# A change to a kernel

A Trainium2 kernel in raw Bass. Each change is traced through the code before it is run; then its result is given, and at the end why.

## The inputs

From the reference program:

~~~python
D_MODEL = 1024
BATCH = 1
SEQ = 512
DEPTH = 2
N_META = 16
MLA_HEADS = 8
Q_LORA = 384
KV_LORA = 256
QK_NOPE = 64
QK_ROPE = 32
V_HEAD = 64
ROPE_THETA = 10000.0
Q_BLOCK = 128
HG_HEADS = 4
HG_KDIM = 128
HG_VDIM = 128
HG_CHUNK = 64
D_FF = 2816
EPS = 1e-6
NEG_BIG = -1e30
F_MIN = 1e-20
MLA_WIDTH = MLA_HEADS * V_HEAD
HG_FWIDTH = HG_HEADS * HG_KDIM
HG_WIDTH = HG_HEADS * HG_VDIM
IN_SPLITS = (Q_LORA, KV_LORA, QK_ROPE, HG_FWIDTH, HG_FWIDTH, HG_WIDTH, HG_WIDTH, D_MODEL, D_MODEL)
D_IN = sum(IN_SPLITS)
DEPTH_2 = 1
SSM_WIDTH = D_MODEL // 2
SSM_GROUP = 16
SSM_GROUPS = SSM_WIDTH // SSM_GROUP
SSM_STATE = 64
N_HEADS = 8
HEAD_DIM = 64
ATTN_WIDTH = N_HEADS * HEAD_DIM
KV_DIM = HEAD_DIM
IDX_HEADS = 4
IDX_DIM = 64
INDEX_TOPK = 256
N_BRANCH = 2
D_FF_2 = -(-8 * D_MODEL // (3 * 256)) * 256
RMS_EPS = 1e-6
DT_MIN = 1e-3
DT_MAX = 1e-1
IN_SIZES = (SSM_WIDTH, ATTN_WIDTH, KV_DIM, KV_DIM, IDX_HEADS * IDX_DIM, IDX_DIM, IDX_HEADS, N_BRANCH * D_MODEL)
def setup_inputs(seed=0):
    out = dict(first_inputs(seed))
    for name, value in second_inputs(seed + 1).items():
        if name != "x":
            out[name + "_2"] = value
    return out
def setup_inputs(seed=0):
    import zlib
    import numpy as np
    out = dict(_drawn_inputs(seed))
    spreads = {}
    factors = {'ffn1_norm': 3.308,
     'mix_norm': 3.058,
     'q_norm': 8.0,
     'kv_norm': 8.0,
     'hg_lb_raw': 2.827,
     'hg_norm': 4.759,
     'ffn2_norm': 3.972,
     'norm1_g_2': 4.723,
     'A_re_2': 64.0,
     'A_im_2': 36.392,
     'log_dt_2': 36.976,
     'B_re_2': 51.296,
     'B_im_2': 51.168,
     'C_re_2': 51.352,
     'C_im_2': 51.816,
     'b_glu_2': 44.317,
     'q_norm_g_2': 8.0,
     'k_norm_g_2': 8.0,
     'idx_k_norm_g_2': 7.672,
     'norm2_g_2': 3.569}
    for name, (base, spread) in spreads.items():
        noise = np.random.default_rng([zlib.crc32(name.encode()), seed]).standard_normal(out[name].shape)
        drawn = base * np.exp(spread * noise) if base else spread * noise
        out[name] = __import__('jax').numpy.asarray(drawn.astype(out[name].dtype))
    for name, factor in factors.items():
        out[name] = (out[name] * factor).astype(out[name].dtype)
    return out
~~~

## The kernel

This version passes the check below. Parts that the changes do not touch are left out, as marked.

~~~python
from contextlib import ExitStack
import itertools
import numpy as np
import concourse.bass as bass
from concourse import mybir
F32 = mybir.dt.float32
F32R = mybir.dt.float32r
I32 = mybir.dt.int32
ALU = mybir.AluOpType
ACT = mybir.ActivationFunctionType
AX = mybir.AxisListType.X
P = 128
D = 1024
KD = D // P
N_META, SEQ = 16, 512
T1 = N_META + SEQ
DEPTH = 2
# ... lines 18 to 20 left out
QLORA, KVLORA = 384, 256
KQ, KKV = QLORA // P, KVLORA // P
QK = NOPE + ROPE
HG = 4
DFF = 2816
FT = DFF // P
SEGS = (8, 8, 6)
# ... lines 28 to 34 left out
U_F1 = 0
# ... lines 36 to 41 left out
U_WO = U_PROJ + 16
U_F2 = U_WO + KD
# ... lines 44 to 51 left out
U_F3 = U_WO2 + KD
# ... lines 53 to 57 left out
SPL, PAIRS = 4, 2
# ... lines 59 to 67 left out
C_PH = C_KIDX + CH + 1
C_EPS = C_PH + 6
NCONST = C_EPS + 4
V_GAIN = 0
V_LAYER = 72
V_D, V_BG, V_QG, V_KG, V_IG = 92, 96, 100, 101, 102
NVEC = 104
# ... lines 75 to 88 left out
def build(nc, a, out):
    with ExitStack() as ctx:
        place = [16512]
        def at(name, shape, dt=F32, offset=None):
            n = int(np.prod(shape[1:])) * 4
            o = place[0] if offset is None else offset
            if offset is None:
                place[0] += -(-n // 32) * 32
            return nc.alloc_sbuf_tensor_at(name, list(shape), dt, offset=o)
        hT = at("hT", [P, KD, T1])
        xh = at("xh", [P, KD, T1], F32R)
        xl = at("xl", [P, KD, T1], F32R)
        gat = at("gat", [P, 2 * KD * T1], F32, place[0] - 2 * KD * T1 * 4)
        wo_ = place[0]
        raw = at("raw", [P, SPL, KD * P])
        wl = at("wl", [P, SPL, KD * P], F32R, wo_)
        wh = at("wh", [P, SPL, KD * P], F32R)
        oa = place[0]
        ah = at("ah", [P, KD, T1], F32R)
        al = at("al", [P, KD, T1], F32R)
# ... lines 109 to 114 left out
        rstd = at("rstd", [P, T1])
        con = at("con", [P, NCONST])
        vec = at("vec", [P, NVEC])
# ... lines 118 to 120 left out
        gcur = at("gcur", [P, 4 * KD])
# ... lines 122 to 134 left out
        negt = at("negt", [P, 1280])
# ... lines 136 to 141 stand in the diff
            return con[:, o:o + n]
# ... lines 143 to 146 left out
        aux45 = ctx.enter_context(nc.psum_tensor("aux45", [P, 2, 512], F32))
        aux67 = ctx.enter_context(nc.psum_tensor("aux67", [P, 2, 512], F32))
        sb = [pair[i][:, 1, :] for i in range(2)]
        bank = [aux45[:, 0, :], aux45[:, 1, :], aux67[:, 0, :], aux67[:, 1, :]]
        raw_loaded = [ctx.enter_context(nc.semaphore(f"raw_loaded{i}")) for i in range(SPL)]
# ... lines 152 to 158 stand in the diff
                  "u_perm u_out u_in s5_par tab_ok wt_done wt_copied mk_done mk_copied toep_in x_done z_ok zs_done st_ok "
# ... lines 160 to 164 left out
        def landed(l, k, i=0):
            return ((B2 // SPL + k // SPL if l is None else l * (LAYER // SPL) + k // SPL) + i + 1) * 16
        def U(l, k, i=0):
            return (B2 + k if l is None else l * LAYER + k) + i * 4
        def apart(eng):
            eng.sem_inc(S["apart"], 1)
        def halves(ap, th):
            return ap.rearrange("p (a t) -> p a t", a=2)
        def psum_pair(k, th):
            if 2 * th == SEQ:
                return halves(pair[k % PAIRS][:, 0, :], th)
            return pair[k % PAIRS][:, :, 0:th]
        def tm(i, n=T1):
            return tmp[:, i * T1:i * T1 + n]
        GS, US, A32, SG, SQ, SQA = range(6)
# ... lines 180 to 183 left out
        NORMS = 5
        TILES = KD + KQ + KKV + KD + KD
# ... lines 186 to 231 left out
        negm = [negt[:, 64 * i * (i + 1):64 * (i + 1) * (i + 2)] for i in range(4)]
# ... lines 233 to 238 stand in the diff
                self.tiles = [(k, kt, kk) for k, kt in units for kk in range(kt)]
# ... lines 240 to 295 left out
            def at(self, n):
                return self.first + n // HEADS, n % HEADS
# ... lines 298 to 315 left out
        def _(sp):
            def load(l, k, src, kt, i=0):
                sp.wait_ge(S["gemm_done"], U(l, k, i) + 1)
                apart(sp)
                sp.dma_start(raw[:, k % SPL, 0:kt * P].rearrange("p (k m) -> p k m", k=kt), src).then_inc(raw_loaded[k % SPL], 16)
            def cols(w, l, k0, kt, c0):
                if l is None:
                    v = w[k0 * P:(k0 + kt) * P, :].rearrange("(k p) m -> p k m", p=P)
# ... lines 324 to 338 stand in the diff
                            load(l, k + j, cols(down, l, f0, nf, j * P + i * (4 * P)), nf, i)
                    k += KD
                    f0 += nf
            def tiles(l, ub, w, n, kt, c0=0):
                with sp.Fori(0, n // 4) as i:
# ... lines 344 to 350 stand in the diff
                for j in range(6):
                    load(l, U_UQ + j, cols(a["w_uq"], l, 0, KQ, j * P), KQ)
# ... lines 353 to 355 left out
                for n, sec in enumerate((0, 3, 1, 2)):
                    for j in range(4):
                        load(l, U_HG + 4 * n + j, cols(a["w_in"], l, 0, KD, h0 + sec * 512 + j * P), KD)
                tiles(l, U_GATE, a["w_in"], 2 * KD, KD, h0 + 2048)
# ... lines 360 to 366 stand in the diff
            tiles(None, U_GLU, a["w_glu_2"], 4, 4)
# ... lines 368 to 378 stand in the diff
                nc.gpsimd.tensor_tensor(wl[:, k % SPL, 0:n], raw[:, k % SPL, 0:n], wh[:, k % SPL, 0:n].bitcast(F32),
                                        ALU.subtract).then_inc(S["split_done"], 1)
            def run(l, k, kts, turns):
# ... lines 382 to 391 stand in the diff
                    else:
                        run(l, k, [KD] * 4, nf // 2)
# ... lines 394 to 400 stand in the diff
                    split(l, U_UQ + j, KQ)
                run(l, U_UKV, [KKV] * 4, 2)
                run(l, U_HG, [KD] * 4, 4)
                run(l, U_GATE, [KD] * 4, 4)
# ... lines 405 to 411 stand in the diff
                    pool.wait_ge(S["coef_ok"], 1)
                for tab, na, nb, xr, xi, kn in ((WW[b % 2], 0, 1, Dr, Di, CH), (EE[b % 2], 2, 3, Cr, Ci, CH + 1)):
                    if b >= 2:
                        pool.wait_ge(S["mk_done" if kn == CH else "y_done"], b - 1)
                    for g0, n in ((0, 8),) if kn == CH else ((0, 4), (4, 4)):
# ... lines 417 to 425 left out
                        add = nc.gpsimd.tensor_tensor(part, part, t, ALU.add)
# ... lines 427 to 455 left out
            for g in range(EARLY + 5, 16):
                split(None, U_GATE2 + g, KD)
# ... lines 458 to 464 stand in the diff
                whole = part is None
                part = range(kt) if whole else part
                if part[0] == 0:
                    pe.wait_ge(S["split_hi"], U(l, k, i) + 1)
                    pe.wait_ge(S["evacuated"], U(l, k, i) + (PAIRS if alone else 1))
# ... lines 470 to 472 left out
                def term(kk, n):
# ... lines 474 to 476 left out
                    wk, first, last = w[:, s, kk * P:(kk + 1) * P], kk == 0 and n == 0, kk == kt - 1 and n == 2
# ... lines 478 to 498 left out
                if part[-1] == kt - 1:
                    mm.then_inc(S["gemm_done"], 1)
            def norm_sum(t, T, pa=aux45, sq=SQA):
                pe.wait_ge(S["consts_in"], 16)
# ... lines 503 to 507 left out
            def norm_sum_2(pa, sq, last):
                for n, x in enumerate((sq, last)):
                    pe.wait_ge(*((S["sq_ok"], KD - 1), (S["sq_act"], KD))[n])
# ... lines 511 to 517 stand in the diff
                    peel = 0
                    if g == 0:
                        peel = 1
                        for j in range(4):
                            gemm(l, k + j, KD, (xh, xl), th,
# ... lines 523 to 530 stand in the diff
                            gemm(l, k + j, nf, (ah, al), th, i,
                                 ready=(lambda kk, f0=f0: (S["a_ready"], fi * FT + f0 + kk + 1)) if j == 0 else None)
                    k += KD
                    f0 += nf
# ... lines 535 to 543 left out
            def attention(A, lhs_q, rhs_k, v_of, mask_of, between=None, after=None, tail=None):
# ... lines 545 to 571 left out
                def turn(n):
                    i, h = A.at(n)
                    st, sz = tt[i]
                    pe.wait_ge(sm["p_done"], n + 1)
                    apart(pe)
                    round_free()
                    for x, c in enumerate(A.chunks[n]):
                        ks, kn = tt[c]
                        mm = nc.tensor.transpose(A.turned(n, x, kn, sz), pbuf[n % 2][0:sz, ks:ks + kn], ident[0:sz, 0:sz])
                    mm.then_inc(sm["pt_done"], 1)
# ... lines 582 to 620 left out
            def v_turns(src, base):
                for i, (st, sz) in enumerate(TT1):
# ... lines 623 to 626 left out
                        mm = nc.tensor.transpose(bank[2 + i % 2][0:sz, j * 128:(j + 1) * 128], src(j, st, sz), ident)
# ... lines 628 to 634 stand in the diff
                         sums=((norm_sum, (xb + KD, T1)),) if j == 0 else None)
                    if j == KQ:
# ... lines 637 to 641 left out
                def rotate(u, pa=aux45, src=SG):
                    pe.wait_ge(S["evacuated"], U(l, u) + 1 + PAIRS)
# ... lines 644 to 721 left out
                for h in range(HG):
                    for x in range(2):
                        gemm(l, U_PROJ + 2 * h + x, 4, (ah[:, 0:4, :], al[:, 0:4, :]), T // 2, t0=t0,
                             ready=(lambda kk: (S["yo_ready"], l * 8 + kk + 1)) if h == x == 0 else None)
                        if x == 0 and 1 <= h < HG - 1:
# ... lines 727 to 733 stand in the diff
                pe.wait_ge(S["n2_sq"], j + 1)
                if j >= 1:
                    pe.wait_ge(S["n2_rms"], j)
                nc.tensor.matmul(bank[2], bd64, tm(SQ, SEQ), start=True, stop=True).then_inc(S["n2_ss"], 1)
# ... lines 738 to 828 left out
            def more2(n, slot):
                for k, kt, kk in PLAN2.parts[n][slot]:
                    if k < U_GLU:
                        xs = (xh, xl)
                    elif k < U_PROJ2:
                        xs = (ah, al)
                        pe.wait_ge(S["gl_ready"], kk + 1)
                    else:
                        xs = (ah[:, 4:8, :], al[:, 4:8, :])
                        pe.wait_ge(S["yo_ready"], DEPTH * 8 + kk + 1)
                    gemm(None, k, kt, xs, th, part=(kk,))
            pe.wait_ge(S["y_sb"], 4)
            attention(at2, lambda h, st, sz: q2[64 * (h % 2):64 * (h % 2) + 64, h // 2, st:st + sz],
                      lambda h, c0, c1: kk2[64 * (h % 2):64 * (h % 2) + 64, c0:c1],
                      lambda x, kn, h: vtk[0:kn, x, 0:64], mask2, lambda n: more2(n, 0), lambda n: more2(n, 1),
# ... lines 844 to 850 stand in the diff
            for m in range(KD):
                act.dma_start(hT[:, m, :], a["h_in"][m * P:(m + 1) * P, :]).then_inc(h_in[m], 16)
            act.wait_ge(S["warm"], 1)
            nc.scalar.activation(nmx[:, 0:1], nmx[:, 0:1], ACT.Square)
            def hi(l, k, i, n):
                act.wait_ge(raw_loaded[k % SPL], landed(l, k, i))
                nc.scalar.activation(wh[:, k % SPL, 0:n], raw[:, k % SPL, 0:n], ACT.Copy).then_inc(S["split_hi"], 1)
            def ahead(l, k, i=0, turns=1):
                kts = KT2 if l is None else KT1 + KT1[:AHEAD]
                if k + AHEAD < len(kts):
                    first = 0 if turns > 1 else 4 * i if isinstance(i, int) else 0
                    n = {kts[k + AHEAD + first + 4 * t] for t in range(turns)}
                    assert len(n) == 1
                    hi(l, k + AHEAD, i, P * n.pop())
            def prep(src, gain, hi, T, sq=SQ):
                nc.scalar.activation(tm(sq, T), src, ACT.Square)
                nc.scalar.activation(hi, src, ACT.Copy, scale=gain).then_inc(S["norm_act"], 1)
# ... lines 868 to 871 left out
            def units(l, k, n):
# ... lines 873 to 894 stand in the diff
                    if g == len(SEGS) - 1:
                        last(l, k, nrm, gain, T)
                    elif hook is not None:
                        for m in range(KD):
                            ahead(l, k + m)
                            hook(g, m)
                    else:
                        units(l, k, KD)
                    k += KD
                    f0 += nf
            def residual(l, ub, nrm, gain, T):
                for m in range(KD):
                    act.wait_ge(S["evacuated"], U(l, ub + m) + 1 + PAIRS)
                    prep(hT[:, m, T1 - T:T1], gain(m), xh[:, m, 0:T], T)
                    ahead(l, ub + m)
                rms(nrm, T, D, rstd)
# ... lines 911 to 923 left out
            def store(l, ub, nrm, gain, T):
# ... lines 925 to 928 left out
            def gate(l, ub, g, T, sets):
# ... lines 930 to 966 left out
            for m in range(KD):
# ... lines 968 to 971 left out
                if m == 2:
                    act.dma_start(con[:, :], a["shape_consts"]).then_inc(S["consts_in"], 16)
# ... lines 974 to 979 left out
            act.wait_ge(S["consts_in"], 16)
            rms(0, T1, D, rstd)
# ... lines 982 to 988 stand in the diff
                    ahead(l, U_C + j)
                rms(nb + 1, T1, QLORA, rstd_q, aux45, 1, QK ** -0.5)
                rms(nb + 2, T1, KVLORA, rstd_kv, aux67)
                for j in range(1 + 6 + 8):
                    ahead(l, U_C + 5 + j)
                    if j == 6:
                        act.wait_ge(S["rope_ready"], 3 * l + 1)
                        nc.scalar.activation(kT[64:96, :, :], tm(ROPED[0])[64:96, :].unsqueeze(1).broadcast_to([ROPE, HEADS, T1]),
                                             ACT.Copy).then_inc(S["rope_copied"], 1)
# ... lines 998 to 1039 left out
                def hg_rms(h):
                    act.wait_ge(S["hgss"], l * HG + h + 1)
                    nc.scalar.activation(halves(tm(HRMS[h % 2]), T1), (aux45, aux67)[h % 2][:, :, 0:T1 // 2], ACT.Sqrt,
                                         scale=1.0 / 128, bias=eps[:, 0:1]).then_inc(S["hgrms"], 1)
# ... lines 1044 to 1051 left out
                for h in range(HG):
                    act.wait_ge(S["yb_in"], l * HG + h + 1)
                    nc.scalar.activation(ah[:, 4 + h, :], tm(A32), ACT.Copy).then_inc(S["ybhi"], 1)
# ... lines 1055 to 1058 left out
                    if h < HG - 2:
                        hg_rms(h + 2)
# ... lines 1061 to 1067 stand in the diff
                        act.dma_start(dst.rearrange("p g c -> p (g c)"), a[name]).then_inc(S["s5_par"], 16)
                    act.wait_ge(S["s5v_in"], 16)
# ... lines 1070 to 1073 left out
                if (g, m) == (1, 4):
                    act.wait_ge(S["s5_pre"], 2)
                    nc.scalar.activation(PT.rearrange("p n g k -> p (n g k)"), ANG, ACT.Sin, scale=TWO_PI_IN).then_inc(S["act_step"], 1)
# ... lines 1077 to 1127 left out
            def angles(b):
                act.wait_ge(S["s5_pre"], 3 + b)
                nc.scalar.activation(tmp[:, 0:512], tmp[:, 0:512], ACT.Sin, scale=-TWO_PI_IN, bias=con[:, C_PH + 5:C_PH + 6])
                nc.scalar.activation(tmp[:, 512:1024], tmp[:, 512:1024], ACT.Sin,
                                     scale=con[:, C_PH + 4:C_PH + 5]).then_inc(S["act_step"], 1)
# ... lines 1133 to 1182 left out
            def s5_out(n):
# ... lines 1184 to 1211 left out
                if 0 <= j < 4:
                    act.wait_ge(S["gl_in"], 4 + j + 1)
                    nc.scalar.activation(ah[:, 4 + j, 0:SEQ], glu[j], ACT.Copy, scale=0.5).then_inc(S["gl_hi"], 1)
# ... lines 1215 to 1219 left out
            for j in range(4):
                nc.scalar.activation(ah[:, j, 0:SEQ], oT[:, j, 0:SEQ], ACT.Copy).then_inc(S["oth"], 1)
            ahead(None, U_PROJ2 + 6)
# ... lines 1223 to 1229 stand in the diff
            step = Seq(dve, S["dve_step"])
            v = nc.vector
            def evac(l, k, dst, scale, th, i=0, alone=False):
                dve.wait_ge(S["gemm_done"], U(l, k, i) + 1 + SPL)
                v.tensor_tensor(halves(dst, th), psum_pair(0 if alone else k, th), halves(scale, th), ALU.mult).then_inc(S["evacuated"], 1)
            def evac_tanh(k, dst, gate):
                dve.wait_ge(S["gemm_done"], U(None, k) + 1 + SPL)
                v.scalar_tensor_tensor(dst, gate, 1.0, psum_pair(k, SEQ // 2).rearrange("p a t -> p (a t)"), ALU.add, ALU.mult).then_inc(S["evacuated"], 1)
# ... lines 1238 to 1253 left out
            def residual(l, ub, factor, t0, nrm, gain, T):
                for m in range(KD):
                    add_residual(l, ub + m, m, factor, T)
                    prep(t0 + m, hT[:, m, T1 - T:T1], gain(m), xh[:, m, 0:T], xl[:, m, 0:T], T, m == 0)
                inv_rms(nrm, T, rstd)
            def residual_twice(l, ub, factor, t0, gain, T):
# ... lines 1260 to 1273 left out
                for m in range(KD):
                    add_residual(l, ub + m, m, factor, T)
# ... lines 1276 to 1297 stand in the diff
                            add_residual(l, k + m, m, factor, T)
                            hook(g, m)
                    elif g < len(SEGS) - 1:
                        with dve.Fori(0, KD // 4) as i:
                            for j in range(4):
                                add_residual(l, k + j, i * 4 + j, factor, T, i)
                    else:
                        last(k)
                    k += KD
                    f0 += nf
            def gate(l, ub, g, T, sets, scale):
# ... lines 1309 to 1315 left out
            def merged(l, ub, gates, T, m0):
                def lo(m):
                    dve.wait_ge(S["mhi_done"], m0 + m + 1)
                    v.tensor_tensor(ml[:, m, 0:T], tm(MB[m % 2], T), mh[:, m, 0:T].bitcast(F32), ALU.subtract).then_inc(S["m_ready"], 1)
# ... lines 1320 to 1328 left out
                    v.tensor_tensor(buf, buf, gates[:, m, :], ALU.add).then_inc(S["m_done"], 1)
# ... lines 1330 to 1414 left out
            dve.wait_ge(S["consts_in"], 16)
# ... lines 1416 to 1420 left out
            for l in range(DEPTH):
                nb, xb = 1 + l * NORMS, KD + l * TILES
                th = T1 // 2
                v.tensor_copy(pcur[:, :], lpar[:, bass.ds(l, 1), :].rearrange("p l n -> p (l n)"))
                v.tensor_copy(gcur[:, 0:3 * KD], vec[:, bass.ds(l * 24, 24)])
# ... lines 1426 to 1432 stand in the diff
                    if j == KQ - 1:
                        dve.wait_ge(S["ss_done"], nb + 2)
                inv_rms(nb + 1, T1, rstd_q)
                def rope(n, pa=aux45, src=SG):
# ... lines 1437 to 1441 left out
                    v.tensor_tensor(tm(ROPED[n]), tm(US), tm(A32), ALU.add).then_inc(S["rope_ready"], 1)
# ... lines 1443 to 1494 left out
                for i, (st, sz) in enumerate(TT1):
# ... lines 1496 to 1545 left out
                    ds = bank[3].rearrange("p (h v) -> p h v", h=HG)
# ... lines 1547 to 1556 left out
                for h in range(HG):
# ... lines 1558 to 1561 left out
                    v.scalar_tensor_tensor(tm(A32), tm(US), pcur[:, 13:14], HGT[:, h, :], ALU.mult, ALU.mult).then_inc(S["yb_in"], 1)
# ... lines 1563 to 1567 left out
                    v.tensor_tensor(al[:, 4 + h, :], tm(A32), ah[:, 4 + h, :].bitcast(F32), ALU.subtract).then_inc(S["yo_ready"], 1)
                merged(l, U_PROJ + KD, gates, T, l * KD)
# ... lines 1570 to 1576 stand in the diff
            def reduce_angle(x, t):
                step(v.tensor_scalar(t, x, 1.0 / (2 * np.pi), MAGIC, ALU.mult, ALU.add))
# ... lines 1579 to 1582 left out
            def turns(y, t):
# ... lines 1584 to 1763 left out
                        v.tensor_copy(halves(glu[k - U_GLU], th), psum_pair(k, th)).then_inc(S["evacuated"], 1)
# ... lines 1765 to 1798 left out
            for j in range(4):
                dve.wait_ge(S["oth"], DEPTH * 4 + j + 1)
                v.tensor_tensor(al[:, j, 0:SEQ], oT[:, j, 0:SEQ], ah[:, j, 0:SEQ].bitcast(F32), ALU.subtract).then_inc(S["yo_ready"], 1)
            merged(None, U_PROJ2 + KD, gates2, SEQ, DEPTH * KD)
            residual(None, U_WO2, 0.5, X2, n2 + 1, lambda m: vec[:, V_GAIN + 64 + m:V_GAIN + 65 + m], SEQ)
# ... lines 1804 to 1810 stand in the diff
    r = np.arange(P)
# ... lines 1812 to 1822 left out
    for lv in range(8):
        half = 1 << lv >> 1
# ... lines 1825 to 1833 left out
    for n, (lo, hi) in enumerate(((0.25, 0.0), (0.5, 0.25), (0.25, 0.5), (0.5, -0.25), (TWO_PI_IN, -TWO_PI_IN), (h, h))):
# ... lines 1835 to 1837 left out
def layouts(x):
# ... lines 1839 to 1854 left out
    def cols(v):
        return v.reshape(-1, P).T
# ... lines 1857 to 1880 left out
~~~

## The check

Each version is built for the chip and then run in the instruction-level simulator with its race detector on. The run must end, and the outputs must be finite and agree with the reference within bounds. A version can fail by a data race, a semaphore race, a deadlock, NaN or inf, wrong values, a read of memory that it has not written, or a refusal by the build. The simulator fills memory that was never written with NaN and refuses most reads of bytes that still belong to an earlier tile. The race detector takes semaphore waits and drains, with what follows from them, as order. Queue order serves between TensorE's matmuls and transposes, except in the row-tile case below; on another engine it does not order a compute instruction's write after an earlier compute instruction's read, whatever the distance. It also counts as data races, when nothing orders them, two engines on one PSUM bank and 32-partition quadrant, reads included; two matmuls from different row tiles of one tiling mode into one bank and quadrant; and two Pool instructions in which different Q7 cores both read or both write the same 16 partitions, the cores being counted from each operand's start partition. A wait on an engine's compute instruction covers its earlier compute instructions. Most reads of SBUF or PSUM bytes last written under another tensor's name are refused, padding included.

## Change 1, to the kernel above

~~~diff
--- before.py
+++ after.py
@@ -136,6 +136,10 @@
         negr = at("negr", [P, 1280], F32R, ngo)
         orr = place[0]
         R = at("R", [P, 13120])
+        TH = at("TH", [P, 4 * 4 * T1 // 2], F32R, orr)
+        TL = at("TL", [P, 4 * 4 * T1 // 2], F32R, orr + 8 * T1 * 4)
+        SH = at("SH", [P, 4 * 512], F32R, orr + 16 * T1 * 4)
+        SL = at("SL", [P, 4 * 512], F32R, orr + 16 * T1 * 4 + 8192)
         mh = at("mh", [P, KD, T1], F32R, orr)
         ml = at("ml", [P, KD, T1], F32R, orr + KD * T1 * 4)
         def cc(o, n=128):
@@ -152,7 +156,7 @@
         h_in = [ctx.enter_context(nc.semaphore(f"h_in{m}")) for m in range(KD)]
         gate_stored = [ctx.enter_context(nc.semaphore(f"gate_stored{i}")) for i in range(2)]
         S = {n: ctx.enter_context(nc.semaphore(n)) for n in ("apart warm s5v_in gate_sig gates_in split_hi split_done gemm_done evacuated norm_act x_ready ss_done rms_done rstd_ok "
-                  "silu_done a_done ahi_done a_ready sig_done m_done mhi_done m_ready consts_in params_in "
+                  "w_prod w_p1 w_read w_free w_gate w_sum w_hi w_lo w_x w_t w_thi w_tlo silu_done a_done ahi_done a_ready sig_done m_done mhi_done m_ready consts_in params_in "
                   "dve_step act_step cur_ok rot_done rope_ready rope_copied vt_done vt_copied "
                   "hg_act s5_pre kd_ready lv_done merged_lv kq_ready kht_done kht_copied ds_done s_ready o_done o_evac "
                   "hgsq hgss hgrms yb_in ybhi yo_ready oth "
@@ -233,6 +237,17 @@
         gates1 = gat[:, :].rearrange("p (m t) -> p m t", t=T1)
         gates2 = gat[:, 0:2 * KD * SEQ].rearrange("p (m t) -> p m t", t=SEQ)
         hgv = [gst[:, 0, :], gst[:, 1, :], negt[:, 0:T1], negt[:, T1:2 * T1]]
+        HK4 = 512
+        def wt32(th):
+            return R[:, 8 * T1:8 * T1 + 16 * th].rearrange("p (n k t) -> p n k t", n=4, k=4)
+        def wth(th):
+            return TH[:, 0:16 * th].rearrange("p (n k t) -> p n k t", n=4, k=4)
+        def wtl(th):
+            return TL[:, 0:16 * th].rearrange("p (n k t) -> p n k t", n=4, k=4)
+        ws32 = R[:, 16 * T1 + 2048:16 * T1 + 4096]
+        wbank = [aux45[:, 0, :], aux45[:, 1, :], aux67[:, 0, :], aux67[:, 1, :]]
+        def wpair(fs, g, i):
+            return 10 * fs + (0, 3, 7)[g] + i
         class Plan:
             def __init__(self, steps, slices, units):
                 self.slices, self.units = slices, units
@@ -324,15 +339,24 @@
                     return v[:, :, bass.ds(c0, P)]
                 v = w[:, k0 * P:(k0 + kt) * P, :].rearrange("l (k p) m -> l p k m", p=P)
                 return v[bass.ds(l, 1), :, :, bass.ds(c0, P)].rearrange("l p k m -> (l p) k m")
-            def ffn(l, ub, gate, up, down, up0, hold=False):
+            def ffn(l, ub, gate, up, down, up0, hold=False, fs=None):
                 f0, k = 0, ub
                 for nf in SEGS:
-                    with sp.Fori(0, nf // 2) as i:
+                    first = int(f0 == 0 and fs is not None)
+                    for turn in range(first):
                         for j in range(2):
-                            load(l, k + 2 * j, cols(gate, l, 0, KD, (f0 + j) * P + i * (2 * P)), KD, i)
-                            if hold and f0 == j == 0:
+                            load(l, k + 2 * j, cols(gate, l, 0, KD, (f0 + j) * P), KD)
+                            if hold and j == 0:
                                 sp.wait_ge(h_in[3], 16)
-                            load(l, k + 2 * j + 1, cols(up, l, 0, KD, up0 + (f0 + j) * P + i * (2 * P)), KD, i)
+                            load(l, k + 2 * j + 1, cols(up, l, 0, KD, up0 + (f0 + j) * P), KD)
+                    with sp.Fori(0, nf // 2 - first) as i:
+                        for j in range(2):
+                            f, kj = f0 + 2 * first + j, k + 4 * first + 2 * j
+                            pair_ = [cols(gate, l, 0, KD, f * P + i * (2 * P)), cols(up, l, 0, KD, up0 + f * P + i * (2 * P))]
+                            if j == 1 and fs is not None:
+                                pair_.reverse()
+                            load(l, kj, pair_[0], KD, i)
+                            load(l, kj + 1, pair_[1], KD, i)
                     k += 2 * nf
                     with sp.Fori(0, KD // 4) as i:
                         for j in range(4):
@@ -344,7 +368,7 @@
                     for j in range(4):
                         load(l, ub + j, cols(w, l, 0, kt, c0 + j * P + i * (4 * P)), kt, i)
             for l in range(DEPTH):
-                ffn(l, U_F1, a["ffn1_w_gu"], a["ffn1_w_gu"], a["ffn1_w_down"], DFF, l == 0)
+                ffn(l, U_F1, a["ffn1_w_gu"], a["ffn1_w_gu"], a["ffn1_w_down"], DFF, l == 0, fs=2 * l)
                 for j in range(KQ + KKV):
                     load(l, U_C + j, cols(a["w_in"], l, 0, KD, j * P), KD)
                 load(l, U_C + 5, cols(a["w_kpe"], l, 0, KD, 0), KD)
@@ -360,7 +384,7 @@
                 tiles(l, U_PROJ, a["w_proj_attn"], KD, 4)
                 tiles(l, U_PROJ + KD, a["w_proj_rec"], KD, 4)
                 tiles(l, U_WO, a["w_out"], KD, KD)
-                ffn(l, U_F2, a["ffn2_w_gu"], a["ffn2_w_gu"], a["ffn2_w_down"], DFF)
+                ffn(l, U_F2, a["ffn2_w_gu"], a["ffn2_w_gu"], a["ffn2_w_down"], DFF, fs=1 if l == 0 else None)
             for j in range(13):
                 load(None, U_IN2 + j, cols(a["w_in_2"], None, 0, KD, IN2[j] * P), KD)
             tiles(None, U_GATE2, a["w_in_2"], 2 * KD, KD, 13 * P)
@@ -368,11 +392,13 @@
             tiles(None, U_PROJ2, a["w_proj_ssm_2"], KD, 4)
             tiles(None, U_PROJ2 + KD, a["w_proj_attn_2"], KD, 4)
             tiles(None, U_WO2, a["w_out_2"], KD, KD)
-            ffn(None, U_F3, a["w_ffn_gate_2"], a["w_ffn_up_2"], a["w_ffn_down_2"], 0)
+            ffn(None, U_F3, a["w_ffn_gate_2"], a["w_ffn_up_2"], a["w_ffn_down_2"], 0, fs=3)
         @block.gpsimd
         def _(pool):
             pool.sem_inc(S["gemm_done"], SPL)
             pool.sem_inc(S["evacuated"], PAIRS)
+            pool.sem_inc(S["w_prod"], 5)
+            pool.sem_inc(S["w_free"], 1)
             def split(l, k, kt, i=0):
                 n = kt * P
                 pool.wait_ge(S["split_hi"], U(l, k, i) + 1)
@@ -382,10 +408,31 @@
                 with pool.Fori(0, turns) as i:
                     for j in range(4):
                         split(l, k + j, kts[j], i)
-            def ffn(l, ub, beside=None):
+            def w_split(l, k, n, i):
+                s = (k + 1) % SPL
+                pool.wait_ge(S["w_sum"], n * 2 + 2)
+                split(l, k, KD, i)
+                for x in range(2):
+                    pool.wait_ge(S["w_hi"], n * 2 + x + 1)
+                    sl = slice(1024 * x, 1024 * x + 1024)
+                    nc.gpsimd.tensor_tensor(SL[:, sl], ws32[:, sl], SH[:, sl].bitcast(F32), ALU.subtract).then_inc(S["w_lo"], 1)
+                pool.wait_ge(S["split_hi"], U(l, k + 1, i) + 1)
+                nc.gpsimd.tensor_tensor(wl[:, s, HK4:2 * HK4], raw[:, s, HK4:2 * HK4], wh[:, s, HK4:2 * HK4].bitcast(F32),
+                                        ALU.subtract).then_inc(S["split_done"], 1)
+            def ffn(l, ub, beside=None, fs=None):
                 k = ub
                 for g, nf in enumerate(SEGS):
-                    if beside is not None and g == len(SEGS) - 1:
+                    if fs is not None:
+                        first = int(g == 0)
+                        if first:
+                            for j in range(4):
+                                split(l, k + j, KD)
+                        with pool.Fori(0, nf // 2 - first) as i:
+                            k0 = k + 4 * first
+                            split(l, k0, KD, i)
+                            split(l, k0 + 1, KD, i)
+                            w_split(l, k0 + 2, wpair(fs, g, i), i)
+                    elif beside is not None and g == len(SEGS) - 1:
                         for j in range(2 * nf):
                             split(l, k + j, KD)
                             next(beside, None)
@@ -394,7 +441,7 @@
                     run(l, k + 2 * nf, [nf] * 4, KD // 4)
                     k += 2 * nf + KD
             for l in range(DEPTH):
-                ffn(l, U_F1)
+                ffn(l, U_F1, fs=2 * l)
                 for j in range(6):
                     split(l, U_C + j, KD)
                 for j in range(6):
@@ -405,7 +452,7 @@
                 run(l, U_PROJ, [4] * 4, 4)
                 run(l, U_WO, [KD] * 4, 2)
                 if l < DEPTH - 1:
-                    ffn(l, U_F2)
+                    ffn(l, U_F2, fs=1)
             pstep = Seq(pool, S["pool_step"])
             def tables(b):
                 if b == 0:
@@ -458,7 +505,7 @@
             run(None, U_GLU, [4] * 4, 1)
             run(None, U_PROJ2, [4] * 4, 4)
             run(None, U_WO2, [KD] * 4, 2)
-            ffn(None, U_F3)
+            ffn(None, U_F3, fs=3)
         @block.tensor
         def _(pe):
             def gemm(l, k, kt, xs, th, i=0, ready=None, t0=0, sums=None, part=None, alone=False):
@@ -511,7 +558,40 @@
                     for h in range(2):
                         mm = nc.tensor.matmul(pa[:, h, 0:th], ones, tm(x)[:, h * th:(h + 1) * th], start=(n == 0), stop=(n == 1))
                 mm.then_inc(S["ss_done"], 1)
-            def ffn(l, ub, fi, x0, T, nrm):
+            def winograd(l, k, n, i, fs, th):
+                s, s1 = k % SPL, (k + 1) % SPL
+                rows = (slice(0, th), slice(th, 2 * th))
+                def weights(hi, lo, at):
+                    return [lambda kk, w=w: w[:, at + kk * P:at + kk * P + P] for w in (hi, lo)]
+                def tokens(k0, half):
+                    return [lambda kk, x=x: x[:, k0 + kk, rows[half]] for x in (xh, xl)]
+                def combined(m):
+                    return [lambda kk, x=x: x[:, m, kk, :] for x in (wth(th), wtl(th))]
+                def product(b, w, x, lo=None):
+                    for t, (u, y) in enumerate(((w[0], x[0]), (w[0], x[1]), (w[1], x[0]))):
+                        if t == 2 and lo is not None:
+                            pe.wait_ge(*lo)
+                        for kk in range(4):
+                            mm = nc.tensor.matmul(wbank[b][:, 0:th], u(kk), y(kk), start=t == 0 and kk == 0, stop=t == 2 and kk == 3)
+                    return mm
+                up, gate = (wh[:, s, :], wl[:, s, :]), (wh[:, s1, :], wl[:, s1, :])
+                pe.wait_ge(S["split_hi"], U(l, k, i) + 1)
+                pe.wait_ge(S["w_free"], n + 1)
+                product(0, weights(*up, 0), tokens(0, 0), lo=(S["split_done"], U(l, k, i) + 1)).then_inc(S["w_prod"], 1)
+                pe.wait_ge(S["w_tlo"], 4 * fs + 4)
+                pe.wait_ge(S["w_hi"], n * 2 + 1)
+                product(1, weights(SH, SL, 512), combined(1), lo=(S["w_lo"], n * 2 + 1)).then_inc(S["w_prod"], 1)
+                pe.wait_ge(S["w_hi"], n * 2 + 2)
+                product(3, weights(SH, SL, 1024), combined(2), lo=(S["w_lo"], n * 2 + 2)).then_inc(S["w_prod"], 1)
+                product(2, weights(SH, SL, 0), combined(0)).then_inc(S["w_prod"], 1)
+                pe.wait_ge(S["w_p1"], n + 1)
+                product(0, weights(*up, HK4), tokens(4, 0)).then_inc(S["gemm_done"], 1)
+                pe.wait_ge(S["split_hi"], U(l, k + 1, i) + 1)
+                pe.wait_ge(S["w_read"], n * 3 + 1)
+                product(1, weights(*gate, HK4), combined(3), lo=(S["split_done"], U(l, k + 1, i) + 1)).then_inc(S["gemm_done"], 1)
+                pe.wait_ge(S["w_read"], n * 3 + 2)
+                product(3, weights(SH, SL, 1536), tokens(4, 1)).then_inc(S["w_prod"], 1)
+            def ffn(l, ub, fi, x0, T, nrm, fs=None):
                 th = T // 2
                 k, f0 = ub, 0
                 for g, nf in enumerate(SEGS):
@@ -523,8 +603,10 @@
                                  ready=(lambda kk: (S["x_ready"], x0 + kk + 1)) if j == 0 else None,
                                  sums=((norm_sum, (nrm, T)),) if j == 0 else None)
                     with pe.Fori(0, nf // 2 - peel) as i:
-                        for j in range(4):
+                        for j in range(4 if fs is None else 2):
                             gemm(l, k + 4 * peel + j, KD, (xh, xl), th, i)
+                        if fs is not None:
+                            winograd(l, k + 4 * peel + 2, wpair(fs, g, i), i, fs, th)
                     k += 2 * nf
                     with pe.Fori(0, KD // 4) as i:
                         for j in range(4):
@@ -628,7 +710,7 @@
                     mm.then_inc(S["vt_done"], 1)
             for l in range(DEPTH):
                 xb = KD + l * TILES
-                ffn(l, U_F1, l * 2, l * TILES, T1, xb)
+                ffn(l, U_F1, l * 2, l * TILES, T1, xb, 2 * l)
                 th = T1 // 2
                 for j in range(KQ + KKV):
                     gemm(l, U_C + j, KD, (xh, xl), th, ready=(lambda kk: (S["x_ready"], xb + kk + 1)) if j == 0 else None,
@@ -727,7 +809,7 @@
                             hg_sum(h + 1)
                 proj(l, U_PROJ + KD, (ah[:, 4:8, :], al[:, 4:8, :]), T // 2, l * 8 + 4, t0)
                 wo(l, U_WO, T // 2, l * KD)
-                ffn(l, U_F2, l * 2 + 1, xb + KD + KQ + KKV, T, xb + 2 * KD + KQ + KKV)
+                ffn(l, U_F2, l * 2 + 1, xb + KD + KQ + KKV, T, xb + 2 * KD + KQ + KKV, 1 if l == 0 else None)
             x2 = KD + DEPTH * TILES
             th = SEQ // 2
             def norm2(j):
@@ -844,7 +926,7 @@
                       lambda x: gemm(None, U_PROJ2 + KD - 2 + x, 4, (ah[:, 4:8, :], al[:, 4:8, :]), th))
             proj(None, U_PROJ2 + KD, (ah[:, 0:4, :], al[:, 0:4, :]), th, DEPTH * 8 + 4)
             wo(None, U_WO2, th, DEPTH * KD)
-            ffn(None, U_F3, 2 * DEPTH, x2, SEQ, x2 + KD)
+            ffn(None, U_F3, 2 * DEPTH, x2, SEQ, x2 + KD, 3)
         @block.scalar
         def _(act):
             act.dma_start(vec[:, :], a["vectors"]).then_inc(S["params_in"], 16)
@@ -873,22 +955,61 @@
                 with act.Fori(0, n // 4) as i:
                     for j in range(4):
                         ahead(l, k + j, i, n // 4)
-            def ffn(l, ub, fi, T, nrm, gain, last, hook=None):
+            def w_his(l, k, n, i):
+                s = k % SPL
+                act.wait_ge(raw_loaded[s], landed(l, k, i))
+                nc.scalar.activation(wh[:, s, HK4:2 * HK4], raw[:, s, HK4:2 * HK4], ACT.Copy).then_inc(S["split_hi"], 1)
+                for x in range(2):
+                    act.wait_ge(S["w_sum"], n * 2 + x + 1)
+                    sl = slice(1024 * x, 1024 * x + 1024)
+                    nc.scalar.activation(SH[:, sl], ws32[:, sl], ACT.Copy).then_inc(S["w_hi"], 1)
+            def w_tile(fs, kk, T, own):
+                if kk >= 2:
+                    act.wait_ge(S["w_t"], 4 * fs + kk - 1)
+                nc.scalar.activation(tm((SQ, SQA)[kk % 2], T), hT[:, kk, T1 - T:T1], ACT.Copy, scale=own(kk)).then_inc(S["w_x"], 1)
+            def w_thi(fs, kk, th):
+                act.wait_ge(S["w_t"], 4 * fs + kk + 1)
+                nc.scalar.activation(wth(th)[:, :, kk, :], wt32(th)[:, :, kk, :], ACT.Copy).then_inc(S["w_thi"], 1)
+            def ffn(l, ub, fi, T, nrm, gain, last, hook=None, fs=None, own=None):
                 k, f0 = ub, 0
+                if fs is not None:
+                    w_tile(fs, 0, T, own)
+                    w_tile(fs, 1, T, own)
                 for g, nf in enumerate(SEGS):
-                    def turn(i, turns, k=k, f0=f0):
+                    def turn(i, turns, k=k, f0=f0, g=g, tile0=0, early=False):
+                        if fs is not None and not early:
+                            w_his(l, k + 3, wpair(fs, g, i), i)
                         for j in range(2):
                             n = fi * FT + f0 + j + i * 2
-                            act.wait_ge(S["evacuated"], U(l, k + 2 * j, i) + 1 + PAIRS)
+                            if j == 1 and fs is not None and not early:
+                                act.wait_ge(S["w_gate"], wpair(fs, g, i) + 1)
+                            else:
+                                act.wait_ge(S["evacuated"], U(l, k + 2 * j, i) + 1 + PAIRS)
                             nc.scalar.activation(tm(SG, T), tm(GS, T), ACT.Silu).then_inc(S["silu_done"], 1)
-                            ahead(l, k + 2 * j, i, turns)
+                            if j == 0 and fs is not None and not early:
+                                act.wait_ge(S["w_prod"], wpair(fs, g, i) * 5 + 6)
+                                nc.scalar.activation(tm(SQA)[:, 0:T // 2], wbank[0][:, 0:T // 2], ACT.Copy).then_inc(S["w_p1"], 1)
+                            else:
+                                ahead(l, k + 2 * j, i, turns)
                             act.wait_ge(S["a_done"], n + 1)
-                            nc.scalar.activation(ah[:, bass.ds(j + i * 2, 1), 0:T].rearrange("p o t -> p (o t)"), tm(A32, T),
+                            nc.scalar.activation(ah[:, bass.ds(tile0 + j + i * 2, 1), 0:T].rearrange("p o t -> p (o t)"), tm(A32, T),
                                                  ACT.Copy).then_inc(S["ahi_done"], 1)
                             ahead(l, k + 2 * j + 1, i, turns)
+                            if early:
+                                for kk in (2 * j, 2 * j + 1):
+                                    w_thi(fs, kk, T // 2)
+                                if j == 0:
+                                    w_tile(fs, 2, T, own)
+                                    w_tile(fs, 3, T, own)
                     peel = nf != KD
-                    with act.Fori(0, nf // 2 - peel) as i:
-                        turn(i, nf // 2 - peel)
+                    early = int(g == 0 and fs is not None)
+                    if early:
+                        turn(0, 1, early=True)
+                        with act.Fori(0, nf // 2 - 1) as i:
+                            turn(i, nf // 2 - 1, k + 4, f0 + 2, tile0=2)
+                    else:
+                        with act.Fori(0, nf // 2 - peel) as i:
+                            turn(i, nf // 2 - peel)
                     if peel:
                         turn(nf // 2 - 1, 1)
                     k += 2 * nf
@@ -982,7 +1103,7 @@
             for l in range(DEPTH):
                 nb = 1 + l * NORMS
                 act.wait_ge(S["cur_ok"], l + 2)
-                ffn(l, U_F1, l * 2, T1, nb, lambda m: gcur[:, KD + m:KD + m + 1], residual)
+                ffn(l, U_F1, l * 2, T1, nb, lambda m: gcur[:, KD + m:KD + m + 1], residual, None, 2 * l, lambda m: gcur[:, m:m + 1])
                 for j in range(KQ + KKV):
                     act.wait_ge(S["evacuated"], U(l, U_C + j) + 1 + PAIRS)
                     prep(ckr[:, j, :], pcur[:, j:j + 1], ah[:, j, :], T1)
@@ -1061,7 +1182,8 @@
                 merged(l, U_PROJ + KD, T, l * KD)
                 residual(l, U_WO, nb + 3, lambda m: gcur[:, 2 * KD + m:2 * KD + m + 1], T)
                 if l < DEPTH - 1:
-                    ffn(l, U_F2, l * 2 + 1, T, nb + 4, lambda m: gcur[:, 3 * KD + m:3 * KD + m + 1], residual)
+                    ffn(l, U_F2, l * 2 + 1, T, nb + 4, lambda m: gcur[:, 3 * KD + m:3 * KD + m + 1], residual, None, 1,
+                        lambda m: gcur[:, 2 * KD + m:2 * KD + m + 1])
             def s5_tables(g, m):
                 if (g, m) == (0, 0):
                     for dst, name in ((Br, "B_re"), (Bi, "B_im"), (Cr, "C_re"), (Ci, "C_im")):
@@ -1223,7 +1345,7 @@
             ahead(None, U_PROJ2 + 7)
             merged(None, U_PROJ2 + KD, SEQ, DEPTH * KD)
             residual(None, U_WO2, n2 + 1, lambda m: vec[:, V_GAIN + 64 + m:V_GAIN + 65 + m], SEQ)
-            ffn(None, U_F3, 2 * DEPTH, SEQ, None, None, store)
+            ffn(None, U_F3, 2 * DEPTH, SEQ, None, None, store, None, 3, lambda m: vec[:, V_GAIN + 64 + m:V_GAIN + 65 + m])
             act.wait_ge(S["stored"], 16 * KD)
         @block.vector
         def _(dve):
@@ -1276,22 +1398,90 @@
                     if m >= 1:
                         tile(m - 1)
                 tile(KD - 1)
-            def ffn(l, ub, fi, T, factor, last, hook=None):
+            def w_sums(l, k, n, i):
+                s, s1 = k % SPL, (k + 1) % SPL
+                a11, a12, a21, a22 = raw[:, s, 0:HK4], raw[:, s, HK4:2 * HK4], raw[:, s1, 0:HK4], raw[:, s1, HK4:2 * HK4]
+                s1_, s2_, s3_, s4_ = (ws32[:, 512 * x:512 * x + 512] for x in range(4))
+                dve.wait_ge(raw_loaded[s], landed(l, k, i))
+                dve.wait_ge(raw_loaded[s1], landed(l, k + 1, i))
+                dve.wait_ge(S["w_prod"], n * 5 + 5)
+                step(v.tensor_tensor(s1_, a21, a22, ALU.add))
+                v.tensor_tensor(s2_, s1_, a11, ALU.subtract).then_inc(S["w_sum"], 1)
+                v.tensor_tensor(s3_, a11, a21, ALU.subtract)
+                dve.wait_ge(S["w_sum"], n * 2 + 1)
+                v.tensor_tensor(s4_, a12, s2_, ALU.subtract).then_inc(S["w_sum"], 1)
+            def w_tokens(fs, kk, T, own):
+                th = T // 2
+                x = tm((SQ, SQA)[kk % 2], T)
+                b12, b21, b22 = x[:, th:T], hT[:, kk + 4, T1 - T:T1 - th], hT[:, kk + 4, T1 - th:T1]
+                t1, t2, t3, t4 = (wt32(th)[:, n, kk, :] for n in range(4))
+                dve.wait_ge(S["w_x"], 4 * fs + kk + 1)
+                step(v.tensor_tensor(t1, b12, x[:, 0:th], ALU.subtract))
+                step(v.scalar_tensor_tensor(t2, b22, own(kk + 4), t1, ALU.mult, ALU.subtract))
+                v.scalar_tensor_tensor(t3, b22, own(kk + 4), b12, ALU.mult, ALU.subtract)
+                v.scalar_tensor_tensor(t4, b21, own(kk + 4), t2, ALU.mult, ALU.subtract).then_inc(S["w_t"], 1)
+            def w_tlo(fs, kk, th):
+                dve.wait_ge(S["w_thi"], 4 * fs + kk + 1)
+                v.tensor_tensor(wtl(th)[:, :, kk, :], wt32(th)[:, :, kk, :], wth(th)[:, :, kk, :].bitcast(F32), ALU.subtract).then_inc(S["w_tlo"], 1)
+            def winograd(l, k, n, i, T):
+                th = T // 2
+                a, b, c, d = (x[:, 0:th] for x in wbank)
+                p1, u2, u3, u4 = tm(SQA)[:, 0:th], tm(SQ)[:, 0:th], tm(SQ)[:, th:T], tm(SQA)[:, th:T]
+                dve.wait_ge(S["w_p1"], n + 1)
+                dve.wait_ge(S["w_prod"], n * 5 + 7)
+                v.tensor_tensor(u2, b, p1, ALU.add).then_inc(S["w_read"], 1)
+                dve.wait_ge(S["w_prod"], n * 5 + 8)
+                dve.wait_ge(S["w_read"], n * 3 + 1)
+                v.tensor_tensor(u3, d, u2, ALU.add).then_inc(S["w_read"], 1)
+                dve.wait_ge(S["w_prod"], n * 5 + 9)
+                dve.wait_ge(S["w_read"], n * 3 + 2)
+                v.tensor_tensor(tm(GS)[:, th:T], c, u3, ALU.add)
+                v.tensor_tensor(u4, c, u2, ALU.add).then_inc(S["w_read"], 1)
+                dve.wait_ge(S["gemm_done"], U(l, k, i) + 1 + SPL)
+                v.tensor_tensor(tm(US)[:, 0:th], a, p1, ALU.add)
+                dve.wait_ge(S["gemm_done"], U(l, k + 1, i) + 1 + SPL)
+                step(v.tensor_tensor(tm(GS)[:, 0:th], b, u3, ALU.add))
+                v.tensor_tensor(tm(GS, T), tm(GS, T), rstd[:, 0:T], ALU.mult).then_inc(S["w_gate"], 1)
+                dve.wait_ge(S["w_prod"], n * 5 + 10)
+                dve.wait_ge(S["w_read"], n * 3 + 3)
+                v.tensor_tensor(tm(US)[:, th:T], d, u4, ALU.add).then_inc(S["w_free"], 1)
+                dve.wait_ge(S["w_free"], n + 2)
+                step(v.tensor_tensor(tm(US, T), tm(US, T), rstd[:, 0:T], ALU.mult))
+            def ffn(l, ub, fi, T, factor, last, hook=None, fs=None, own=None):
                 k, f0, th = ub, 0, T // 2
                 apart(dve)
+                def activated(n, tile):
+                    dve.wait_ge(S["silu_done"], n + 1)
+                    v.tensor_tensor(tm(A32, T), tm(SG, T), tm(US, T), ALU.mult).then_inc(S["a_done"], 1)
+                    dve.wait_ge(S["ahi_done"], n + 1)
+                    fsl = bass.ds(tile, 1)
+                    v.tensor_tensor(al[:, fsl, 0:T].rearrange("p o t -> p (o t)"), tm(A32, T),
+                                    ah[:, fsl, 0:T].rearrange("p o t -> p (o t)").bitcast(F32), ALU.subtract).then_inc(S["a_ready"], 1)
                 for g, nf in enumerate(SEGS):
-                    with dve.Fori(0, nf // 2) as i:
+                    early = int(g == 0 and fs is not None)
+                    for j in range(2 * early):
+                        evac(l, k + 2 * j, tm(GS, T), rstd[:, 0:T], th)
+                        evac(l, k + 2 * j + 1, tm(US, T), rstd[:, 0:T], th)
+                        dve.wait_ge(S["evacuated"], U(l, k + 2 * j + 1) + 1 + PAIRS)
+                        activated(fi * FT + j, j)
+                        for kk in (2 * j, 2 * j + 1):
+                            w_tokens(fs, kk, T, own)
+                        for kk in (2 * j, 2 * j + 1):
+                            w_tlo(fs, kk, th)
+                    with dve.Fori(0, nf // 2 - early) as i:
                         for j in range(2):
-                            n = fi * FT + f0 + j + i * 2
-                            evac(l, k + 2 * j, tm(GS, T), rstd[:, 0:T], th, i)
-                            evac(l, k + 2 * j + 1, tm(US, T), rstd[:, 0:T], th, i)
-                            dve.wait_ge(S["silu_done"], n + 1)
-                            dve.wait_ge(S["evacuated"], U(l, k + 2 * j + 1, i) + 1 + PAIRS)
-                            v.tensor_tensor(tm(A32, T), tm(SG, T), tm(US, T), ALU.mult).then_inc(S["a_done"], 1)
-                            dve.wait_ge(S["ahi_done"], n + 1)
-                            fsl = bass.ds(j + i * 2, 1)
-                            v.tensor_tensor(al[:, fsl, 0:T].rearrange("p o t -> p (o t)"), tm(A32, T),
-                                            ah[:, fsl, 0:T].rearrange("p o t -> p (o t)").bitcast(F32), ALU.subtract).then_inc(S["a_ready"], 1)
+                            kj, tile = k + 4 * early + 2 * j, 2 * early + j + i * 2
+                            if j == 1 and fs is not None:
+                                winograd(l, kj, wpair(fs, g, i), i, T)
+                            else:
+                                if fs is not None:
+                                    w_sums(l, kj + 2, wpair(fs, g, i), i)
+                                evac(l, kj, tm(GS, T), rstd[:, 0:T], th, i)
+                                dve.wait_ge(S["gemm_done"], U(l, kj + 1, i) + 1 + SPL)
+                                v.tensor_tensor(halves(tm(US, T), th), psum_pair(kj + 1, th), halves(rstd[:, 0:T], th),
+                                                ALU.mult).then_inc(S["evacuated"], 1 if fs is None else 3)
+                                dve.wait_ge(S["evacuated"], U(l, kj + 1, i) + 1 + PAIRS)
+                            activated(fi * FT + f0 + tile, tile)
                     k += 2 * nf
                     if g < len(SEGS) - 1 and hook is not None:
                         for m in range(KD):
@@ -1426,7 +1616,7 @@
                 v.tensor_copy(gcur[:, 3 * KD:], gnx[:, bass.ds(l, 1), :].rearrange("p l n -> p (l n)")).then_inc(S["cur_ok"], 1)
                 dve.wait_ge(S["cur_ok"], l + 2)
                 ffn(l, U_F1, l * 2, T1, 0.5,
-                    lambda k: residual(l, k, 0.5, xb, nb, lambda m: gcur[:, KD + m:KD + m + 1], T1))
+                    lambda k: residual(l, k, 0.5, xb, nb, lambda m: gcur[:, KD + m:KD + m + 1], T1), None, 2 * l, lambda m: gcur[:, m:m + 1])
                 for j in range(KQ + KKV):
                     evac(l, U_C + j, ckr[:, j, :], rstd[:, :], th)
                     prep(xb + KD + j, ckr[:, j, :], pcur[:, j:j + 1], ah[:, j, :], al[:, j, :], T1, j in (0, KQ))
@@ -1570,7 +1760,8 @@
                 residual(l, U_WO, 1.0, xb + KD + KQ + KKV, nb + 3, lambda m: gcur[:, 2 * KD + m:2 * KD + m + 1], T)
                 if l < DEPTH - 1:
                     ffn(l, U_F2, l * 2 + 1, T, 0.5,
-                        lambda k: residual(l, k, 0.5, xb + 2 * KD + KQ + KKV, nb + 4, lambda m: gcur[:, 3 * KD + m:3 * KD + m + 1], T))
+                        lambda k: residual(l, k, 0.5, xb + 2 * KD + KQ + KKV, nb + 4, lambda m: gcur[:, 3 * KD + m:3 * KD + m + 1], T),
+                        None, 1, lambda m: gcur[:, 2 * KD + m:2 * KD + m + 1])
             n2 = 1 + DEPTH * NORMS
             X2 = KD + DEPTH * TILES
             th = SEQ // 2
@@ -1804,7 +1995,7 @@
             def last(k):
                 for m in range(KD):
                     add_residual(None, k + m, m, 1.0, SEQ)
-            ffn(None, U_F3, 2 * DEPTH, SEQ, 1.0, last)
+            ffn(None, U_F3, 2 * DEPTH, SEQ, 1.0, last, None, 3, lambda m: vec[:, V_GAIN + 64 + m:V_GAIN + 65 + m])
 GAINS = ("ffn1_norm", "mix_norm", "ffn2_norm")
 def shape_constants():
     c = np.zeros((P, NCONST), np.float32)
~~~

### Trace

1. The diff in order.
 - Allocation: TH, TL, SH, SL over R, with no growth.
 - 14 new semaphores; helpers `wt32`, `wth`, `wtl`, `ws32`, `wbank` (aux45/aux67), `wpair`.
 - SP: the first turn of segment 0 is peeled when `fs` is set; each later trip loads up before gate in its second pair. Calls get fs 0, 1, 2, 3.
 - Pool: `w_prod` starts at 5, `w_free` at 1; `w_split` is added.
 - PE: `winograd` replaces two gemms per trip.
 - ACT: `w_his`, `w_tile`, `w_thi`, the p1 copy.
 - DVE: `w_sums`, `w_tokens`, `w_tlo`, `winograd`; the up evacuation now increments by 3.

2. Overlaps, in floats of R (T1 = 528). TH is 0..4224. TL is 4224..8448, exactly where `wt32` begins (`R[:, 8 * T1:`). SH is 8448..10496. SL is 10496..12544, exactly `ws32`. All lie below 13120. TL is written as `wt32 - wth` element on element, for th = 264 and for th = 256, since both views share an offset and a shape. SL over `ws32` works likewise, and `wl` sits on `raw` because its offset is `wo_`. Each low part therefore destroys its source, so readers of the source must finish first.

3. Can Pool destroy s2 before DVE reads it for `s4_`? `w_split` first waits `w_sum` n*2+2, which comes from the s4 instruction. That wait also precedes `split(l, k, ...)`, which destroys the raw blocks a11, a12. ACT reads each ws32 half before `w_hi`, and Pool waits for that. The upper gate half is destroyed only after `split_hi` U(k+1)+1. The lower half stays raw and is never read as `wl`: gate uses only offset HK4. Closed.

4. Algebra. a11, a12 are up and a21, a22 gate, split by K; b11..b22 are K halves by token halves. The sums are S1=a21+a22, S2=S1-a11, S3=a11-a21, S4=a12-S2. The tokens are T1=b12-b11, T2=b22-T1, T3=b22-b12, and t4=b21-T2, a negated T4. Bank 1 holds S2*T2, bank 3 S3*T3, bank 2 S1*T1.
 - u2=P1+P6, u3=u2+P7, u4=u2+P5.
 - GS right = P5+u3; GS left = a22*t4+u3, the sign matching the negation; US left = P2+P1; US right = S4*b22+u4.
 All four are Winograd's outputs. SP reverses j=1 so that unit k+2 is up and k+3 gate, as `w_sums` takes them. `own` scales by gcur[0:KD] for F1 and 2KD for F2, the gains of xh; rstd is applied at the end.

5. Pair numbers: segments hold 3, 4, 3 pairs, bases 0, 3, 7, ten per fs. Segment 0 runs i=0..2 after the peel: 0, 1, 2. Segment 1 gives 3..6 and segment 2 gives 7..9, the last from ACT's peeled integer turn. The next fs starts at 10.

6. Counts on `w_prod`: start 5, and 5 per pair. Pair 0: P1 gives 6 (ACT waits 6), bank 1 gives 7, bank 3 gives 8, bank 2 gives 9, the last gives 10; DVE waits 7, 8, 9, 10. Pair 1's `w_sums` waits 10, so all earlier PE readers of SH and SL are done. Pair 9 (fs 0) waits 50 and ends at 55. `w_read` adds 3 per pair, `w_lo`, `w_hi`, `w_sum` 2, `w_free` 1 from start 1. PE's first `w_prod` increment follows the `w_free` wait, which Pool gives after its `w_prod` increment, so no mixed meeting exists.

7. PSUM reuse. Bank 0 is rewritten after `w_p1`; bank 1 after `w_read` n*3+1; bank 3 after n*3+2, the u3 instruction that read d. The next pair's first product waits `w_free`, from the last read of bank 3, which covers the reads of a, b and c. The engines work in different banks meanwhile. At pair 0, could ACT's rms still read aux45? PE waits `split_hi` of unit ub+6, a later ACT instruction, which covers it. One PSUM input per DVE operation holds throughout.

8. `evacuated`: the up evacuation adds 3, counting k+2 and k+3 early. Does that free a pair too soon? Unit k+4 needs `pair[k % PAIRS]`, last held by k. Its wait, U(k+4)+1 with 2 preset, cannot be met before the +3 instruction, after k's read. DVE's own wait U(k+1)+1+2 also needs that instruction, since k's evacuation alone leaves it one short. The Trainium skill's overview says compute semaphores step by 1; whether a larger step is refused is not stated, as the SBUF and PSUM rules are silent on it. The kernel already adds SPL by `sem_inc`. This remains a small build risk.

9. ACT weight copies. `w_his` handles k+3, and j=0 skips `ahead(l, k)`; the two match when AHEAD is 3. AHEAD's value is in a left-out line. With 3, the early turn prepares units 3..6, `w_his` does 7, and ahead(5), (6), (7) do 8, 9, 10: no gap. The size set in `ahead` stays single because units up to the last trip's reach are all KD, or all in the down group.

10. Same-engine hazards on DVE.
 - A32: `activated` reads it last, and the next write follows a wait on `evacuated` (j=0) or `w_free` and the step (j=1), both later instructions.
 - u2 in SQ: the next pair's write follows the `w_read` n*3+3 and `w_free` waits. At pair 0, earlier reads of SQ by `w_tokens` are covered by `w_thi`, which ACT gives after `w_t`.
 - US: `ahi_done` implies `a_done`, the last read.
 - GS right: `silu_done` covers ACT's read.
 - s3 has no increment, yet s4's increment covers it.
 No gap found.

11. ACT's p1 in SQA: the previous pair's p1 and u4 reads precede `a_done`, which ACT waited. At ffn entry `w_tile` overwrites SQ and SQA; `residual` ends with `rms`, whose body is left out but which uses `norm_sum`'s `ss_done` result. The same holds for `rms(0, ...)` at the start. hT is read by `w_tokens` before any down-group `add_residual`, with `w_thi` between.

12. Deadlock, pair 0. DVE sums wait raw of k+2 and k+3; those loads need gemm_done of k-2 and k-1, which are peeled units. ACT's `w_his` needs those sums; Pool then splits k, k+1, and k+2 after w_sum. PE gemms k, k+1, then P1. ACT does silu, waits P1, copies, and only afterwards waits `a_done`; DVE waits `silu_done`, which precedes the copy. PE's second half waits `w_p1`, from ACT's copy, and `w_read`, which DVE gives after `ahi_done`. ACT's second silu waits `w_gate`, needing gemm_done k+3, already available. No cycle. The early turn alternates tiles 0, 1 then 2, 3 in the same order on both engines, and `w_tile` 2 waits `w_t` 4*fs+1.

13. Previous users of R: for F2 and F3 these include mh and ml, read by the wo gemms. `wt32` is written only after evacuation of the first FFN units, hence after PE passed wo; TH follows `w_t`. l=1's F2 stays without fs, where side work uses Pool and ACT hooks.

14. Forecast: the changed code reads as consistent. The riskiest access is Pool's in-place SL and `wl` write over sums and raw that DVE still needs, closed by `pool.wait_ge(S["w_sum"], n * 2 + 2)`. Residual doubt rests on left-out lines (AHEAD, rms, other R users) and the step of 3. A pass is expected.

Verdict before the run: it passes the check (chance of passing: 75 in 100).

### Result

The version failed with a data race.

~~~text
RaceCondition: Single-core race (core 0)
READ(R_85) without proper synchronization with prior op WRITE(R_85) which is DVE instruction #89, but this READ is only synchronized with DVE instructions through #87.
Prior Instruction I-22688 : DVE TensorTensor wait:S[w_prod]>=R[DVE_tmp_22685] out=[dt.float32@R_85_set+10496:[[13120, 128], [1, 512]]] in=[dt.float32@raw_53_set+3072:[[4096, 128], [1, 512]], dt.float32@raw_53_set+3584:[[4096, 128], [1, 512]]] op=AluOpType.add  update:S[dve_step]++1
Current Instruction I-22690 : DVE TensorTensor wait:S[dve_step]>=19 out=[dt.float32@R_85_set+11008:[[13120, 128], [1, 512]]] in=[dt.float32@R_85_set+10496:[[13120, 128], [1, 512]], dt.float32@raw_53_set+2048:[[4096, 128], [1, 512]]] op=AluOpType.subtract  update:S[w_sum]++1
~~~

## Trying a fix

The message is about `w_sums`: I-22688 writes `s1_` at R+10496, DVE #89, and I-22690 reads it for `s2_`. The reader's wait is the constant `S[dve_step]>=19`, and the read is ordered only behind DVE instructions through #87. `step` fixes its target when the code is built, but the change calls it three times per trip inside `dve.Fori`. The first trip brings the count to 19 and on to 21, so in the second trip 19 is already met before #89 finishes. The other two calls, after the left `tm(GS)` sum and after the `tm(US, T)` product, have the same slip, and the surplus would also weaken every later `step`. A repair by waits on a semaphore that keeps counting up needs targets that follow the pair number. A separate semaphore, three increments per pair, supplies them and leaves `dve_step` with its static count. `w_tokens` runs outside the loop and may keep `step`.

~~~diff
--- before.py
+++ after.py
@@ -157,5 +157,5 @@
         gate_stored = [ctx.enter_context(nc.semaphore(f"gate_stored{i}")) for i in range(2)]
         S = {n: ctx.enter_context(nc.semaphore(n)) for n in ("apart warm s5v_in gate_sig gates_in split_hi split_done gemm_done evacuated norm_act x_ready ss_done rms_done rstd_ok "
-                  "w_prod w_p1 w_read w_free w_gate w_sum w_hi w_lo w_x w_t w_thi w_tlo silu_done a_done ahi_done a_ready sig_done m_done mhi_done m_ready consts_in params_in "
+                  "w_step w_prod w_p1 w_read w_free w_gate w_sum w_hi w_lo w_x w_t w_thi w_tlo silu_done a_done ahi_done a_ready sig_done m_done mhi_done m_ready consts_in params_in "
                   "dve_step act_step cur_ok rot_done rope_ready rope_copied vt_done vt_copied "
                   "hg_act s5_pre kd_ready lv_done merged_lv kq_ready kht_done kht_copied ds_done s_ready o_done o_evac "
@@ -1406,5 +1406,6 @@
                 dve.wait_ge(raw_loaded[s1], landed(l, k + 1, i))
                 dve.wait_ge(S["w_prod"], n * 5 + 5)
-                step(v.tensor_tensor(s1_, a21, a22, ALU.add))
+                v.tensor_tensor(s1_, a21, a22, ALU.add).then_inc(S["w_step"], 1)
+                dve.wait_ge(S["w_step"], n * 3 + 1)
                 v.tensor_tensor(s2_, s1_, a11, ALU.subtract).then_inc(S["w_sum"], 1)
                 v.tensor_tensor(s3_, a11, a21, ALU.subtract)
@@ -1441,5 +1442,6 @@
                 v.tensor_tensor(tm(US)[:, 0:th], a, p1, ALU.add)
                 dve.wait_ge(S["gemm_done"], U(l, k + 1, i) + 1 + SPL)
-                step(v.tensor_tensor(tm(GS)[:, 0:th], b, u3, ALU.add))
+                v.tensor_tensor(tm(GS)[:, 0:th], b, u3, ALU.add).then_inc(S["w_step"], 1)
+                dve.wait_ge(S["w_step"], n * 3 + 2)
                 v.tensor_tensor(tm(GS, T), tm(GS, T), rstd[:, 0:T], ALU.mult).then_inc(S["w_gate"], 1)
                 dve.wait_ge(S["w_prod"], n * 5 + 10)
@@ -1447,5 +1449,6 @@
                 v.tensor_tensor(tm(US)[:, th:T], d, u4, ALU.add).then_inc(S["w_free"], 1)
                 dve.wait_ge(S["w_free"], n + 2)
-                step(v.tensor_tensor(tm(US, T), tm(US, T), rstd[:, 0:T], ALU.mult))
+                v.tensor_tensor(tm(US, T), tm(US, T), rstd[:, 0:T], ALU.mult).then_inc(S["w_step"], 1)
+                dve.wait_ge(S["w_step"], n * 3 + 3)
             def ffn(l, ub, fi, T, factor, last, hook=None, fs=None, own=None):
                 k, f0, th = ub, 0, T // 2
~~~

Pairs run 0 to 39 without a gap, so before pair n `w_step` is exactly 3n and each wait can be met only by the instruction in front of it. Only DVE uses the semaphore, so no new cross-engine wait arises. The new risks are one more semaphore and three more register-held targets. The first trip ran clean as far as the race, but later trips, the segment changes, rounding and `R` users in left-out lines remain untested. A pass is the likelier outcome. Chance of passing: 77 in 100.

The patched version passed the check.

The pass bears out that targets which follow the pair number cure the race. The message itself names only the read of `s1_`; for the other two waits the same need follows from the code. It does not test each hunk alone, and the patched version was not run on a chip. The patch cures the fault: each read keeps one wait that its own producer meets, and no overlap or part of the change is given up. The body of `Seq` is left out, so its build-time count is inferred from the constant wait.

## Why change 1 failed

The code and the message decide the case: a wait inside a runtime loop that must order an instruction of the same trip, on a semaphore that keeps counting up, needs a threshold that rises with the trip. Before the change the loop had no `step`; its A32 read of US waited for `U(l, k + 2 * j + 1, i) + 1 + PAIRS`.

The Trainium skill's VectorE page says DRAIN does not make a same-engine read-after-write safe, but measures a tail read and a scalar operand. Harm to this full 512-element read is not settled.

The trace in hindsight. Step 10 went wrong. It ended "No gap found" after naming "`w_free` and the step" as an order, and took the step for a valid wait on every trip. It never examined the read of `s1_` after its write, nor the left half of GS after its write, nor the read of US by the A32 product after the multiply by `rstd`. The printed code gave the clue: `step = Seq(dve, S["dve_step"])` is called without `n` or `i`, whereas the waits beside it in `w_sums` and `winograd` carry one, and both functions are called under `dve.Fori(0, nf // 2 - early)`. Step 6 counted `w_prod` across pairs but left `dve_step` out; the same count for a second trip would have shown the gap. Step 8's doubt about the increment of 3 was unfounded as a build risk: the failing version reached the simulator. Step 1 also miscounted: the diff adds 12 semaphores, from `w_prod` to `w_tlo`, not 14; this has no bearing on the race.

To carry over. When straight-line code using a build-time step counter is moved into a runtime loop, check that each wait on an increment made in the same trip has a threshold that depends on the trip, and trace a second trip. A wait on something finished before the loop, such as `pe.wait_ge(S["w_tlo"], 4 * fs + 4)`, may keep a constant. Check too that the loop's increments do not satisfy later waits on the same semaphore.
